# A change to a kernel

A Trainium2 kernel in raw Bass. Each change is traced through the code before it is run; then its result is given, and at the end why.

## The inputs

From the reference program:

~~~python
D_MODEL = 1024
BATCH = 1
SEQ = 2048
DEPTH = 1
DEC_BATCH = 8
DEC_SEQ = 4
PAST_LEN = 4096
PAGE_SIZE = 128
HEAD_DIM = 64
D_ATT = D_MODEL // 2
N_HEADS = D_ATT // HEAD_DIM
N_KV_HEADS = 2
IDX_HEADS = 4
IDX_DIM = 64
TOPK_MAX = 256
Q_BLOCK = 128
N_BUCKETS = 32
MAX_DISTANCE = 128
D_SSD = D_MODEL - D_ATT
SSD_HEAD_DIM = 64
SSD_HEADS = D_SSD // SSD_HEAD_DIM
SSD_GROUPS = 2
D_STATE = 64
CONV_W = 4
CONV_DIM = D_SSD + 2 * SSD_GROUPS * D_STATE
SSD_CHUNK = 128
N_EXPERT_GROUPS = 4
EXPERTS_PER_GROUP = 8
N_EXPERTS = N_EXPERT_GROUPS * EXPERTS_PER_GROUP
TOP_K_INNER = 2
D_EXPERT = D_MODEL // 2
ROW_BLOCK = 128
EPS = 1e-6
SPLIT_SIZES = (D_ATT, N_KV_HEADS * HEAD_DIM, N_KV_HEADS * HEAD_DIM, IDX_HEADS * IDX_DIM, IDX_DIM, IDX_HEADS, D_SSD, CONV_DIM, SSD_HEADS)
IN_DIM = D_ATT + 4 * N_KV_HEADS * HEAD_DIM // 2 + IDX_HEADS * IDX_DIM + IDX_DIM + IDX_HEADS + D_SSD + CONV_DIM + SSD_HEADS
kernel_name = 'hymba_dsa_ssd_hier_moe_step'
~~~

The reference program's inputs, by name, type and shape:

~~~text
x_prompt: float32 [1, 2048, 1024]
x_sample: float32 [8, 4, 1024]
cache_k: float32 [1, 320, 128, 2, 64]
cache_v: float32 [1, 320, 128, 2, 64]
cache_kidx: float32 [1, 320, 128, 64]
state_conv: float32 [1, 8, 3, 768]
state_ssm: float32 [1, 8, 8, 64, 64]
page_table: int32 [8, 32]
rel_bias: float32 [32, 8]
norm1_w: float32 [1, 1024]
w_in: float32 [1, 1024, 2380]
conv_w: float32 [1, 4, 768]
conv_b: float32 [1, 768]
dt_bias: float32 [1, 8]
a_log: float32 [1, 8]
d_skip: float32 [1, 8]
ssd_norm_w: float32 [1, 512]
w_out: float32 [1, 1024, 1024]
norm2_w: float32 [1, 1024]
w_router_group: float32 [1, 1024, 4]
b_router_group: float32 [1, 4]
w_router_expert: float32 [1, 1024, 32]
b_router_expert: float32 [1, 32]
w_gate: float32 [1, 32, 1024, 512]
w_up: float32 [1, 32, 1024, 512]
w_down: float32 [1, 32, 512, 1024]
norm_f_w: float32 [1024]
~~~

## The kernel

This version passes the check below. Parts that the changes do not touch are left out, as marked.

~~~python
from contextlib import ExitStack
import numpy as np
import concourse.bass as bass
from concourse import mybir
F32 = mybir.dt.float32
I32 = mybir.dt.int32
U32 = mybir.dt.uint32
BF16 = mybir.dt.bfloat16
ALU = mybir.AluOpType
ACT = mybir.ActivationFunctionType
AX = mybir.AxisListType
ds = bass.ds
P = 128
D = 1024
KD = D // P
SEQ = 2048
DEC_B, DEC_T = 8, 4
DEC = DEC_B * DEC_T
# ... lines 19 to 25 left out
HEADS, KVH, IDXH = 8, 2, 4
TOPK = 256
SSD_H, SSD_G, STATE = 8, 2, 64
CONV_DIM = 768
CT = CONV_DIM // P
XBC0, Z0, DT0 = 1604, 1092, 2372
IN_DIM = 2380
# ... lines 33 to 35 left out
EPS = 1e-6
# ... lines 37 to 41 left out
GROUP = 4
GW = GROUP * P
NG = TILES // GROUP
BUCKETS = 32
BITS = 31
FREE = 2
# ... lines 48 to 52 left out
def rel_bucket(dist):
    n = np.maximum(dist, 0)
    part = (np.log(np.maximum(n, 1).astype(np.float32) / np.float32(16)) / np.float32(np.log(8.0)) * np.float32(16))
    return np.where(n < 16, n, np.minimum(16 + part.astype(np.int32), 31))
def constants():
# ... lines 58 to 96 left out
    cols, at = {}, 0
# ... lines 98 to 100 left out
        cols[k] = (at, at + v.shape[1])
# ... lines 102 to 105 left out
ROWK = 8
PER = P * ROWK // PAGE
MG = NPAGE // PER
PSEG = PAST // MG
SEG = PSEG + DEC_T
def picks():
# ... lines 112 to 124 left out
    cols, at = {}, 0
    for k, v in p.items():
        cols[k] = (at, at + v.shape[1])
# ... lines 128 to 134 left out
class Alloc:
# ... lines 136 to 144 left out
    def sb(self, name, shape, dt=F32):
        return self.ctx.enter_context(self.nc.sbuf_tensor(f"{self.stage}_{name}", shape, dt))
    def ps(self, name, shape=(P, 512), dt=F32):
        return self.ctx.enter_context(self.nc.psum_tensor(f"{self.stage}_{name}", list(shape), dt))
    def sem(self, name):
        sem = self.nc.alloc_semaphore(name=f"{self.stage}_{name}")
# ... lines 151 to 154 left out
def bc(ap, shape):
    return ap.to_broadcast(list(shape))
# ... lines 157 to 168 left out
def project(nc, io, keep):
    with Alloc(nc, "pj") as a:
        w = a.sb("w", [P, KD, IN_DIM])
        x = a.sb("x", [P, GROUP, D])
        junk = keep["xs"][:, 0:D]
        xT = a.sb("xT", [P, KD, GW])
        stage = a.sb("stage", [P, 2, GW])
        qis = a.sb("qis", [P, 2, GW])
        xst = a.sb("xst", [P, 2, 3 + GW])
        halo = a.sb("halo", [P, CT, 3])
# ... lines 179 to 190 stand in the diff
        dk, ctail, scst = x[:, 2, 0:CONV_DIM], x[0:3 * CT, 1, 0:P], x[0:3 * DEC_B, 3, 0:CONV_DIM]
        dprod = x[:, 1, 2 * P:2 * P + CT * DEC].rearrange("p (m b t) -> p m b t", m=CT, t=DEC_T)
        sc, U, bits_i, ub, xb, cand, took, lo16, hi16, cnt, lim, need, low, zero = (keep["se"][n] for n in SEARCH)
        rb, rb31 = a.sb("rb", [BUCKETS, HEADS]), a.sb("rb31", [BUCKETS, HEADS])
# ... lines 195 to 197 left out
        vec = U[:, 0:HEADS * 384].rearrange("p (h c) -> p h c", c=384)
        rbb = sc[0:BUCKETS, 0:HEADS * P].rearrange("p (h c) -> p h c", c=P)
        tp = [a.ps(f"tp{n}") for n in range(2)]
        cm = [a.ps(f"cm{n}") for n in range(2)]
        rw = [a.ps(f"rw{n}") for n in range(2)]
# ... lines 203 to 211 stand in the diff
        rb_ok, vec_ok, vec_cp, skew_w, idx_ok, relu_ok = (a.sem(n) for n in ("rb_ok", "vec_ok", "vec_cp", "skew_w", "idx_ok", "relu_ok"))
        sc_ok, cand_ok, acnt_ok, mask_ok, mask_st = (a.sem(n) for n in ("sc_ok", "cand_ok", "acnt_ok", "mask_ok", "mask_st"))
        block = a.block()
        xp, xs = io["x_prompt"], io["x_sample"]
# ... lines 216 to 241 left out
            return (0, 1) if h else (2,)
        def by_scalar(h):
# ... lines 244 to 267 stand in the diff
                    sp.dma_start(io["mask"][GROUP * h + s][:, 0:keys(h, s)], row_of(h, s)).then_inc(mask_st, 16)
            for g in range(NG):
                if g == 3:
                    store_masks(1)
# ... lines 272 to 287 stand in the diff
                        sp.dma_start(io["qiT"][m][:, t0:t0 + GW], qis[:, m, :]).then_inc(qi_st, 16)
                for m in range(CT):
                    sp.wait_ge(silud, CT * g + m + 1)
                    sp.dma_start(io["xactT"][m, :, t0:t0 + GW], act[:, m % 2, :]).then_inc(act_out[m % 2], 16)
                for s in range(GROUP):
                    n = g * GROUP + s
                    r0 = n * P
                    sp.wait_ge(rw_free, FREE + n + 1)
# ... lines 296 to 298 left out
                    sp.wait_ge(z_free, FREE + n + 1)
# ... lines 300 to 304 left out
            sp.dma_start(io["conv_prompt"][0, 0].rearrange("j (m c) -> m j c", m=CT), ctail).then_inc(last_out, 16)
# ... lines 306 to 312 left out
            for i in range(2):
                sp.wait_ge(st_out[i], 16 * 2 * NG)
                sp.wait_ge(act_out[i], 16 * CT // 2 * NG)
# ... lines 316 to 320 left out
        @block.gpsimd
        def _(pool):
# ... lines 323 to 334 stand in the diff
                if n:
                    pool.wait_ge(conved_p, n)
                pool.tensor_copy(here[:, 0:3], halo[:, m, :])
                pool.wait_ge(cm_free, FREE + use_chunk(g, 8 + m) + 1)
                pool.drain()
                pool.tensor_copy(halo[:, m, :], here[:, GW:GW + 3])
                if n:
                    pool.wait_ge(act_out[m % 2], 16 * n)
                pool.tensor_scalar(dst, here[:, 0:GW], cw[:, m, 0:1], cw[:, m, 4:5], ALU.mult, ALU.add)
                for j in range(1, 4):
                    pool.tensor_scalar(tap[:], here[:, j:j + GW], cw[:, m, j:j + 1], None, ALU.mult)
                    pool.drain()
                    ins = pool.tensor_tensor(dst, dst, tap[:], ALU.add)
# ... lines 348 to 382 stand in the diff
                v.tensor_copy(here[:, 0:3], halo[:, m, :])
                v.wait_ge(cm_free, FREE + use_chunk(g, 8 + m) + 1)
                v.drain()
                v.tensor_copy(halo[:, m, :], here[:, GW:GW + 3])
# ... lines 387 to 389 left out
                v.tensor_scalar(dst, here[:, 0:GW], cw[:, m, 0:1], cw[:, m, 4:5], ALU.mult, ALU.add)
                for j in range(1, 4):
                    v.drain()
                    ins = v.scalar_tensor_tensor(dst, here[:, j:j + GW], cw[:, m, j:j + 1], dst, ALU.mult, ALU.add)
                ins.then_inc(conved_v, 1)
            def row_out(n, s, parts):
                v.wait_ge(rw_done, n + 1)
                if n >= GROUP:
                    v.wait_ge(row_out_st[s], 48 * (n // GROUP))
                src = rw[s % 2]
# ... lines 400 to 403 left out
                v.tensor_copy(keep["dtr"][0:parts, n, :], src[0:parts, 324:332]).then_inc(rw_free, 1)
# ... lines 405 to 413 left out
                        v.tensor_scalar(dst[:, P * s:wd], keep["before"], LOW, None, ALU.mult)
# ... lines 415 to 440 left out
            def steps(h, k0, k1):
                for k in range(k0, k1):
                    v.scalar_tensor_tensor(cand[:], ub[:], bits_i[:, k:k + 1], xb[:], ALU.bitwise_or, ALU.bitwise_xor)
                    v.drain().then_inc(cand_ok, 1)
                    count(h, by_vector(h), ALU.is_lt)
                    v.drain()
                    v.wait_ge(acnt_ok, BITS * h + k + 1)
                    v.tensor_tensor(took[:], cnt[:], lim[:], ALU.is_le)
                    v.drain()
                    shift = bits_i[:, BITS + 1 + k:BITS + 2 + k]
                    v.scalar_tensor_tensor(ub[:], took[:], shift, ub[:], ALU.logical_shift_left, ALU.bitwise_or)
                    v.drain()
            def masks(h):
                mine = slice(by_scalar(h)[0], GROUP)
                part = slice(0, GROUP - mine.start)
# ... lines 456 to 482 left out
                v.drain()
                for s in range(GROUP):
# ... lines 485 to 492 stand in the diff
            v.wait_ge(bits_in, 16 * 6)
# ... lines 494 to 500 stand in the diff
                        v.wait_ge(mask_st, 16 * GROUP * h)
                    for s in range(GROUP):
                        index_scores(h, s)
                    sign(h)
# ... lines 505 to 530 stand in the diff
            v.tensor_copy(dk[3 * DEC:P, 0:512], rw[0][3 * DEC:P, :]).then_inc(d_copied, 1)
            v.wait_ge(d_done, 2)
            v.tensor_copy(keep["V"][0:DEC, n, :], rw[0][DEC:2 * DEC, P:2 * P])
# ... lines 534 to 540 left out
            v.tensor_copy(xdec[:, :, :, 3:7], zp[1][:, 0:CT * DEC].rearrange("p (m b t) -> p m b t", m=CT, t=DEC_T))
            v.drain()
            xd = keep["xactd"][:].rearrange("p m (b t) -> p m b t", t=DEC_T)
            each = [P, CT, DEC_B, DEC_T]
# ... lines 545 to 555 left out
            assert last + 4 == LATE
        @block.scalar
        def _(act_e):
# ... lines 559 to 569 stand in the diff
                act_e.wait_ge(cm_done, u + 1)
                src = cm[u % 2][:]
                scale = 1.0
                if m < 4:
                    scale = HD ** -0.5
                    dst = stage[:, m % 2, :]
                    if 2 * g + m // 2:
                        act_e.wait_ge(st_out[m % 2], 16 * (2 * g + m // 2))
# ... lines 578 to 583 left out
                else:
                    q = CT * g + m - 8
                    if q >= 2:
                        act_e.wait_ge(conved_p if m % 2 else conved_v, q // 2)
                    dst = xst[:, m % 2, 3:3 + GW]
                act_e.activation(dst, src, ACT.Copy, scale=scale).then_inc(cm_free, 1)
            def silu(g, m):
                act_e.wait_ge(conved_p if m % 2 else conved_v, CT // 2 * g + m // 2 + 1)
                buf = act[:, m % 2, :]
                act_e.activation(buf, buf, ACT.Silu).then_inc(silud, 1)
            def z_copy(n, s):
                act_e.wait_ge(z_done, n + 1)
                if n >= 2:
                    act_e.wait_ge(z_out[s % 2], 16 * (n // 2))
                act_e.activation(zst[:, s % 2, :], zp[s % 2][:], ACT.Silu).then_inc(z_free, 1)
            def positive(h, s, kc):
                b = blocks_before(h, s, kc)
                for hd in range(IDXH):
                    act_e.wait_ge(idx_ok, IDXH * b + hd + 1)
                    if b:
                        act_e.wait_ge(sc_ok, IDXH * (b - 1) + hd + 1)
                    bank = (rw if hd < 2 else zp)[hd % 2]
                    act_e.activation(rl[:, hd, 0:width(h, s, kc)], bank[:, 0:width(h, s, kc)], ACT.Relu).then_inc(relu_ok, 1)
            def steps(h, k0, k1):
                for k in range(k0, k1):
                    act_e.wait_ge(cand_ok, BITS * h + k + 1)
                    for s in by_scalar(h):
# ... lines 611 to 617 stand in the diff
                    act_e.wait_ge(skew_w, 16 * HEADS)
                for m in range(14):
                    blocks = blocks_beside(g, m)
                    if h > 0 and (0, 0) in blocks:
                        act_e.wait_ge(mask_ok, GROUP * h)
                    for s, kc in blocks[0:1]:
                        positive(h, s, kc)
                    evac(g, CHUNKS[m])
                    for s, kc in blocks[1:]:
# ... lines 627 to 643 stand in the diff
            n = NG * GROUP
            act_e.wait_ge(d_done, 1)
            act_e.activation(dk[0:DEC, 0:512].rearrange("p (m g d) -> p g m d", g=2, d=HD), rw[0][0:DEC, :].rearrange("p (g m d) -> p g m d", g=2, d=HD), ACT.Copy,
                             scale=HD ** -0.5).then_inc(d_copied, 1)
            act_e.activation(keep["zd"][:], rw[0][2 * DEC:3 * DEC, :], ACT.Silu).then_inc(d_copied, 1)
            act_e.wait_ge(d_turned, 1)
            act_e.activation(keep["qTd"][:], zp[0][:, 0:4 * DEC].rearrange("p (m t) -> p m t", t=DEC), ACT.Copy)
            act_e.activation(keep["kT"][:, SEQ:TOK], tp[1][:, 0:DEC], ACT.Copy)
            act_e.activation(keep["qiTd"][:], tp[1][:, DEC:3 * DEC].rearrange("p (m t) -> p m t", t=DEC), ACT.Copy)
            act_e.activation(keep["kiT"][:, SEQ:TOK], tp[1][:, 3 * DEC:4 * DEC], ACT.Copy).then_inc(d_act, 1)
            act_e.wait_ge(d_conv, 1)
            act_e.activation(keep["xactd"][:], keep["xactd"][:], ACT.Silu).then_inc(d_act, 1)
        @block.tensor
# ... lines 657 to 670 stand in the diff
                if m == 7:
                    return (1024, 1024), HD
                return ({4: 512, 5: 768, 6: 768 + P}.get(m, XBC0 + (m - 8) * P),), P
            def chunk(g, m, width_, k0=0, k1=KD):
                u = use_chunk(g, m)
                starts, cols = chan_cols(m)
                if k0 == 0:
                    pe.wait_ge(cm_free, u + 1)
                for k in range(k0, k1):
                    for n, c0 in enumerate(starts):
                        mm = pe.matmul(cm[u % 2][cols * n:cols * n + cols, 0:width_], w[:, k, c0:c0 + cols], xT[:, k, 0:width_],
                                       start=(k == 0), stop=(k == KD - 1))
                if k1 == KD:
                    mm.then_inc(cm_done, 1)
            def index_products(h, s, kc):
                wd = width(h, s, kc)
                b = blocks_before(h, s, kc)
                for h0 in (0, 2):
                    if b:
                        pe.wait_ge(relu_ok, IDXH * (b - 1) + h0 + 2)
                    for hd in (h0, h0 + 1):
                        hs = slice(HD * (hd % 2), HD * (hd % 2) + HD)
                        bank = (rw if hd < 2 else zp)[hd % 2]
                        pe.matmul(bank[:, 0:wd], qis[hs, hd // 2, P * s:P * s + P], keep["kiT"][hs, GW * kc:GW * kc + wd],
                                  start=True, stop=True).then_inc(idx_ok, 1)
            def token_major(n, s, parts):
                pe.wait_ge(rw_free, n + 1)
                for c0, c1, o in ((512, 768, 0), (1024, Z0, 256), (DT0, IN_DIM, 324)):
                    for k in range(KD):
                        mm = pe.matmul(rw[s % 2][0:parts, o:o + c1 - c0], xT[:, k, s * P:s * P + parts], w[:, k, c0:c1],
                                       start=(k == 0), stop=(k == KD - 1))
                mm.then_inc(rw_done, 1)
                pe.wait_ge(z_free, n + 1)
# ... lines 704 to 722 stand in the diff
                for m in range(14):
                    if g == 0 and m == 0:
                        pe.wait_ge(w_q, 16 * KD)
                    if g == 0 and m == 4:
                        pe.wait_ge(w_a, 16 * KD)
# ... lines 728 to 737 stand in the diff
                if g:
                    pe.wait_ge(relu_ok, IDXH * blocks_before(g, 0, 0))
# ... lines 740 to 742 left out
            pe.wait_ge(cm_free, FREE + 14 * NG)
            pe.wait_ge(conved_v, CT // 2 * NG)
            pe.wait_ge(conved_p, CT // 2 * NG)
            pe.transpose(cm[0][0:3 * CT, 0:P], halo[:].rearrange("p m j -> p (m j)"), ident).then_inc(tail_t, 1)
            pe.wait_ge(sc_in, 16)
# ... lines 748 to 755 stand in the diff
                first = 4 - len(runs)
                for k in range(KD):
                    for t, (c0, c1) in enumerate(runs, first):
                        mm = pe.matmul(rw[bank][DEC * t:DEC * t + DEC, 0:c1 - c0], xT[:, k, 0:DEC], w[:, k, c0:c1], start=(k == 0), stop=(k == KD - 1))
                mm.then_inc(d_done, 1)
            pe.wait_ge(d_copied, 5)
            def turn_sample(out, at, t, c):
                q = slice(DEC * t, DEC * t + DEC)
                return pe.transpose(out[:, DEC * at:DEC * at + DEC], dk[q, c:c + P], ident[q, q])
# ... lines 765 to 772 left out
def ssd_prompt(nc, io, keep):
    with Alloc(nc, "sp") as a:
# ... lines 775 to 777 left out
        after = a.sb("after", [P, P])
        ident_b, mask_b = a.sb("ident_b", [P, P], BF16), a.sb("mask_b", [P, P], BF16)
        half = a.sb("half", [P, 2])
# ... lines 781 to 802 left out
        xs = a.sb("xs", [P, SSD_H, HD])
        cgrp = a.sb("cgrp", [P, NC, H2])
        y = a.sb("y", [P, 2, SSD_H, HD])
        junk = a.sb("junk", [P, 256])
        ssq = a.sb("ssq", [P, 2])
        ms = a.sb("ms", [P, 2])
        rstd = a.sb("rstd", [P, 2])
        yo_sb = a.sb("yo_sb", [P, 2, 512])
        S = a.sb("S", [P, H2, HD])
# ... lines 812 to 815 left out
        par_in, xa_in, z_in = a.sem("par_in"), [a.sem(f"xa_in{n}") for n in range(2)], [a.sem(f"z_in{n}") for n in range(2)]
        prep_v, prep_s, prep_pe = a.sem("prep_v"), a.sem("prep_s"), a.sem("prep_pe")
        turned, scaled, brow_ok, tri_ok, seg_ok, dec_ok, w_ok, yo_ok, yd_ok, st_ok, s_new, xs_ok, xd_ok, skipped, decayed, y_raw, sq_ok, ms_ok, pow_ok, y_ok, y_stored = (
            a.sem(n) for n in ("turned", "scaled", "brow_ok", "tri_ok", "seg_ok", "dec_ok", "w_ok", "yo_ok", "yd_ok", "st_ok",
# ... lines 820 to 824 left out
        def _(sp):
            sp.sem_inc(y_stored, 2)
            for t, name in ((dtb, "dt_bias"), (nega, "a_log"), (dskip, "d_skip"), (normw, "ssd_norm_w")):
                sp.dma_start(t[:], io[name][0:1, :].to_broadcast([P, t.shape[1]])).then_inc(par_in, 16)
            def load_rows(c):
                sp.dma_start(xa[:, c % 2], io["xactT"][:, :, c * P:(c + 1) * P].rearrange("m p t -> p m t")).then_inc(xa_in[c % 2], 16)
# ... lines 831 to 835 left out
            def store(c):
                sp.wait_ge(y_ok, c + 1)
                sp.dma_start(io["cat"][c * P:(c + 1) * P, 512:D], yo_sb[:, c % 2, :]).then_inc(y_sent[c % 2], 16)
            def stored(c):
                sp.wait_ge(y_sent[c % 2], 16 * (c // 2 + 1))
                sp.sem_inc(y_stored, 1)
            for c in range(NC):
                if 2 <= c < 2 + DEC_B:
                    b = c - 2
                    for half in range(2):
                        sp.dma_start(keep["raw"][:, b, half, :].rearrange("q (g n) -> q g n", g=2),
                                     io["state_ssm"][0, b].rearrange("(g c h) p n -> c (h p) g n", g=2, c=2)[half]).then_inc(keep["raw_in"], 16)
# ... lines 848 to 865 left out
        def _(pool):
            pool.memset(half[:], -0.5)
            pool.wait_ge(prep_v, 4)
            def triangle(c):
                pool.wait_ge(seg_ok, c + 1)
                pool.tensor_tensor(tridA[:], bc(keep["upto"].unsqueeze(1), [P, SSD_H, P]),
                                   bc(dA[:, ds(c, 1), :].squeeze(1).unsqueeze(2), [P, SSD_H, P]), ALU.mult).then_inc(tri_ok, 1)
            def power(c):
                pool.wait_ge(ms_ok, c + 1)
                pool.tensor_tensor(rstd[:], ms[:], half[:], ALU.pow).then_inc(pow_ok, 1)
            def skip(c):
# ... lines 877 to 879 left out
                pool.tensor_tensor(xD[:], xs[:], bc(dskip[:].unsqueeze(2), [P, SSD_H, HD]), ALU.mult).then_inc(xd_ok, 1)
            def decay_state(c):
                pool.wait_ge(yo_ok, c + 1)
                pool.tensor_tensor(S[:], S[:], bc(cgrp[:, ds(c, 1), :].squeeze(1).unsqueeze(2), [P, H2, HD]), ALU.mult).then_inc(decayed, 1)
            triangle(0)
            triangle(1)
            pool.wait_ge(par_in, 64)
# ... lines 887 to 899 left out
        def _(s):
# ... lines 901 to 910 left out
            def decays(c, half):
                s.wait_ge(seg_ok, c + 2)
                s.wait_ge(yd_ok, max(c, 1) if isinstance(c, int) else c)
                for n in range(2):
                    s.activation(dec[:, half, 4 * n:4 * n + 4, :], seg[n][:].rearrange("p (h i) -> p h i", i=P), ACT.Exp).then_inc(dec_ok, 1)
# ... lines 916 to 922 left out
            def squares(c, b):
                for g in range(2):
                    s.drain()
                    if g == 0:
                        s.wait_ge(y_raw, c + 1)
                    s.activation(junk[:], y[:, b, 4 * g:4 * g + 4, :], ACT.Square, accum_out=ssq[:, g:g + 1]).then_inc(sq_ok, 1)
# ... lines 929 to 948 left out
            v.tensor_copy(ident_b[:], keep["ident"])
# ... lines 950 to 1042 left out
        def _(pe):
            ident = keep["ident"]
# ... lines 1045 to 1059 left out
            def turn(c, j, b):
                pe.wait_ge(xa_in[b], 16 * j + 16)
                if not (isinstance(c, int) and c == 0):
                    pe.wait_ge(w_ok, 2 * c)
                    pe.wait_ge(xs_ok, c)
                for m in range(4):
                    pe.transpose(px[:, m * P:(m + 1) * P], xa[:, b, m, :], ident)
                pe.transpose(pb[b][:, 0:P], xa[:, b, 4, :], ident)
                for g in range(SSD_G):
                    gs = slice(HD * g, HD * g + HD)
                    if g:
                        pe.drain()
                    mm = pe.matmul(pb[b][:, P + g * P:2 * P + g * P], xa[gs, b, 4, :], xa[gs, b, 5, :], start=True, stop=True)
                mm.then_inc(turned, 1)
# ... lines 1074 to 1108 left out
PSEG = PAST // 4
# ... lines 1110 to 1119 left out
def ssd_sample(nc, io, keep):
    with Alloc(nc, "sd") as a:
# ... lines 1122 to 1127 left out
        S = a.sb("S", [P, B8, 256])
# ... lines 1129 to 1143 left out
        junk, ssq, ms, rstd = a.sb("junk", [R, 256]), a.sb("ssq", [R, 2]), a.sb("ms", [R, 2]), a.sb("rstd", [R, 2])
        tb = [a.ps(f"tb{n}") for n in range(4)]
        px, pb, pg, pyo = (a.ps(n) for n in ("px", "pb", "pg", "pyo"))
        par_in, prep_v, smalls, sums, rows_ok, seg_ok, s_turned, s_copied, exps, segexp, scaled, w_ok, yo_ok, yd_ok, st_ok, s_new, y_raw, sq_ok, ms_ok, pow_ok, y_ok, o_turned, o_copied, pick_in, pt_in, idx_ok, cand_ok, acnt_ok, y_half = (
            a.sem(n) for n in ("par_in", "prep_v", "smalls", "sums", "rows_ok", "seg_ok", "s_turned", "s_copied", "exps", "segexp",
                               "scaled", "w_ok", "yo_ok", "yd_ok", "st_ok", "s_new", "y_raw", "sq_ok", "ms_ok", "pow_ok", "y_ok", "o_turned",
                               "o_copied", "pick_in", "pt_in", "idx_ok", "cand_ok", "acnt_ok", "y_half"))
# ... lines 1151 to 1179 left out
            pool.tensor_tensor(rstd[:], ms[:], keep["half"][0:R, 0:2], ALU.pow).then_inc(pow_ok, 1)
# ... lines 1181 to 1289 left out
        def _(pe):
            ident = keep["ident"]
# ... lines 1292 to 1337 left out
def score_sample(nc, io, keep):
    with Alloc(nc, "ss") as a:
# ... lines 1340 to 1381 left out
        def _(s):
            def steps(k0, k1):
                for k in range(k0, k1):
                    s.wait_ge(sm["cand_ok"], k + 1 - K0)
                    for i in range(MINE, GROUP):
                        s.activation(hits[i][:, 0:keys(i)], row_of(i), ACT.Sign, bias=cand[:, i:i + 1].bitcast(F32), scale=-1.0, accum_out=cnt[:, i:i + 1])
                    s.drain().then_inc(sm["acnt_ok"], 1)
# ... lines 1389 to 1407 left out
        def _(v):
# ... lines 1409 to 1434 left out
            def steps(k0, k1):
                for k in range(k0, k1):
                    v.scalar_tensor_tensor(cand[:], ub[:], bits_i[:, LATE + k:LATE + k + 1], xb[:], ALU.bitwise_or, ALU.bitwise_xor)
                    v.drain().then_inc(sm["cand_ok"], 1)
                    count(range(MINE), ALU.is_lt)
                    v.drain()
                    v.wait_ge(sm["acnt_ok"], k + 1 - K0)
                    v.tensor_tensor(took[:], cnt[:], lim[:], ALU.is_le)
                    v.drain()
                    v.scalar_tensor_tensor(ub[:], took[:], bits_i[:, BITS + 1 + LATE + k:BITS + 2 + LATE + k], ub[:], ALU.logical_shift_left, ALU.bitwise_or)
                    v.drain()
# ... lines 1446 to 1487 left out
        def _(pe):
            ident = keep["ident"]
# ... lines 1490 to 1492 left out
            def turn(b):
                pe.wait_ge(kid_in[b], 16 * MG)
                for m in range(MG):
                    if MG * b + m >= 2:
                        pe.wait_ge(sm["t_cp"], MG * b + m - 1)
                    for j in range(4):
                        mm = pe.transpose(TB[m % 2][:, j * P:(j + 1) * P], kid[:, b, m, j * P:(j + 1) * P], ident)
                    mm.then_inc(sm["t_ok"], 1)
# ... lines 1501 to 1566 left out
def attend_prompt(nc, io, keep):
    with Alloc(nc, "ap") as a:
# ... lines 1569 to 1577 left out
        L = a.sb("L", [P, 2, 2, SEQ])
        PT = a.sb("PT", [P, 2, SEQ])
        zero = a.sb("zero", [P, 1])
        last = a.sb("last", [P, 2, 2, 512])
# ... lines 1582 to 1586 left out
        R = a.sb("R", [P, 512])
# ... lines 1588 to 1596 left out
        part, dcand, dtook = a.sb("part", [P, 1]), a.sb("dcand", [P, 1], I32), a.sb("dtook", [P, 1], I32)
        dub, dxb = keep["ub"], keep["xb"]
        par_in, bias_in, relu_ok, sc_ok, near_ok, masked = (a.sem(n) for n in ("par_in", "bias_in", "relu_ok", "sc_ok", "near_ok", "masked"))
# ... lines 1600 to 1727 left out
        def _(s_):
# ... lines 1729 to 1747 left out
            for u, (i, c) in enumerate(order):
# ... lines 1749 to 1753 left out
                for e in range(2):
# ... lines 1755 to 1758 left out
                    s_.activation(L[:, u % 2, e, 0:n], L[:, u % 2, e, 0:n], ACT.Exp, bias=nm[:, h:h + 1],
                                  accum_out=rs[:, i % 2, h:h + 1]).then_inc(exp_ok, 1)
# ... lines 1761 to 1787 left out
                    v.tensor_scalar(dst[:, P * s:w], keep["before"], LOW, None, ALU.mult)
# ... lines 1789 to 1859 left out
                v.tensor_scalar(rl[:].rearrange("p h n -> p (h n)")[:, 0:SEG], keep["xs"][:], dcand[:].bitcast(F32), None, ALU.is_ge, ALU.add, accum_out=part[:]).then_inc(part_ok, 1)
# ... lines 1861 to 1936 left out
        def _(pe):
            ident = keep["ident"]
# ... lines 1939 to 1958 left out
            def turn(i, c, e, k):
                u = PAIRS * i + c
                o, w = blocks(i)[k]
                t = block0[i] + (2 * c + e) * len(blocks(i)) + k
                if k == 0:
                    pe.wait_ge(exp_ok, 2 * u + e + 1)
                if t >= 2:
                    pe.wait_ge(pt_ok, t - 1)
                for j in range(0, w, P):
                    mm = pe.transpose(TB[t % 2][:, j:j + P], L[:, u % 2, e, o + j:o + j + P], ident)
                mm.then_inc(tp_ok, 1)
# ... lines 1970 to 2004 left out
def attend_sample(nc, io, keep):
    with Alloc(nc, "as") as a:
        B, T = DEC_B, DEC_T
        R = HEADS * T
# ... lines 2009 to 2011 left out
        L = a.sb("L", [P, SEG])
# ... lines 2013 to 2030 left out
        part, need, low, off = (a.sb(n, [P, 1]) for n in ("part", "need", "low", "off"))
# ... lines 2032 to 2082 left out
        def _(s):
            for m in range(MG):
                for n in range(2):
                    dst, src = keys_out(s, n, 0, m)
                    s.activation(dst, src, ACT.Copy).then_inc(sm[f"kt_cp{n}"], 1)
            for b in range(B):
                if b + 1 < B:
                    s.wait_ge(sm["s_ok"], b + 1)
                    for m in range(2):
                        dst, src = keys_out(s, 1, b + 1, m)
# ... lines 2093 to 2099 left out
                if b + 1 < B:
                    for m in range(2, MG):
                        dst, src = keys_out(s, 1, b + 1, m)
# ... lines 2103 to 2108 left out
        def _(v):
# ... lines 2110 to 2140 left out
            for b in range(B):
# ... lines 2142 to 2146 left out
                if b + 1 < B:
                    for m in range(2):
                        dst, src = keys_out(v, 0, b + 1, m)
# ... lines 2150 to 2156 left out
                if b + 1 < B:
                    for m in range(2, MG):
                        dst, src = keys_out(v, 0, b + 1, m)
# ... lines 2160 to 2177 left out
        def _(pe):
            ident = keep["ident"]
# ... lines 2180 to 2182 left out
            def turn(b, m, n):
                if m == 0 and n == 0:
                    pe.wait_ge(k_in[b % 2], 16 * MG * (b // 2 + 1))
                if MG * b + m:
                    pe.wait_ge(sm[f"kt_cp{n}"], MG * b + m)
                for k in range(4):
                    mm = pe.transpose(TB[n][:, k * P:(k + 1) * P], K[:, b % 2, m, (4 * n + k) * P:(4 * n + k + 1) * P], ident)
                mm.then_inc(sm["k_t"], 1)
# ... lines 2191 to 2218 left out
            for b in range(B):
# ... lines 2220 to 2239 left out
                for n in range(2):
                    for k in range(4):
                        src = L[:, 0:PSEG].rearrange("p (q k) -> p k q", k=ROWK)[:, 4 * n + k, :]
# ... lines 2243 to 2261 left out
def mix_out(nc, io, keep):
    with Alloc(nc, "mo") as a:
# ... lines 2264 to 2277 left out
        junk = a.sb("junk", [P, D])
        ones = a.sb("ones", [P, P])
        ssq, ms, rstd, gsum, ngm, ex, s1 = (a.sb(n, [P, 1]) for n in ("ssq", "ms", "rstd", "gsum", "ngm", "ex", "s1"))
# ... lines 2281 to 2300 left out
        tp = a.ps("tp")
# ... lines 2302 to 2306 left out
        c_in, s_in, x_in, q_in, st = ([a.sem(f"{n}{i}") for i in range(2)] for n in ("c_in", "s_in", "x_in", "q_in", "st"))
# ... lines 2308 to 2322 left out
        xp = io["x_prompt"][0]
        xs = io["x_sample"].rearrange("b t d -> (b t) d")
# ... lines 2325 to 2383 left out
                pool.tensor_tensor(rstd[:], ms[:], keep["half"][:, 0:1], ALU.pow).then_inc(sm["pow_ok"], 1)
            pool.wait_ge(sm["ms_ok"], NT)
            pool.tensor_tensor(rstd[0:DEC, :], ms[0:DEC, :], keep["half"][0:DEC, 0:1], ALU.pow).then_inc(sm["pow_ok"], 1)
# ... lines 2387 to 2408 left out
        def _(v):
# ... lines 2410 to 2464 left out
            def turn_cat(t, par):
                groups = rows_of(t) // 32
# ... lines 2467 to 2470 left out
            def step(t, par, project, turn, route):
                if project and not (isinstance(t, int) and t == TILES):
                    turn_cat(t + 1, 1 - par)
                if route:
                    groups = rows_of(t - 2) // 32
# ... lines 2476 to 2602 left out
        xT = a.sb("xT", [P, KD, 2, 32])
# ... lines 2604 to 2608 left out
        pgu, ph, py = a.ps("pgu"), a.ps("ph"), a.ps("py")
# ... lines 2610 to 2748 left out
def combine(nc, io, keep):
    with Alloc(nc, "co") as a:
        NT, NB = TILES + 1, 4
        h, ya, yb, o = (a.sb(n, [P, NB, D]) for n in ("h", "ya", "yb", "o"))
        junk = a.sb("junk", [P, D])
        nf = a.sb("nf", [P, D])
        ssq, ms, rstd = (a.sb(n, [P, NB]) for n in ("ssq", "ms", "rstd"))
        par_in, mixed, sq_ok, ms_ok, pow_ok, o_ok = (a.sem(n) for n in ("par_in", "mixed", "sq_ok", "ms_ok", "pow_ok", "o_ok"))
# ... lines 2757 to 2787 left out
                pool.tensor_tensor(rstd[r, n:n + 1], ms[r, n:n + 1], keep["half"][r, 0:1], ALU.pow).then_inc(pow_ok, 1)
# ... lines 2789 to 2857 left out
def trunk_step(nc, io, stages=99):
    for name, shape in SCRATCH.items():
# ... lines 2860 to 2863 left out
        keep = {
            "const": a.sb("const", [P, CONST.shape[1]]),
            "kT": a.sb("kT", [P, TOK]), "kiT": a.sb("kiT", [P, TOK]), "V": a.sb("V", [P, TILES + 1, P]),
            "widx": a.sb("widx", [P, TILES + 1, IDXH]), "dtr": a.sb("dtr", [P, TILES + 1, SSD_H]),
            "xactd": a.sb("xactd", [P, CT, DEC]), "qTd": a.sb("qTd", [P, 4, DEC]), "qiTd": a.sb("qiTd", [P, 2, DEC]),
            "zd": a.sb("zd", [DEC, 512]), "dt": a.sb("dt", [P, TILES + 1, SSD_H]), "dA": a.sb("dA", [P, TILES + 1, SSD_H]),
            "gate": a.sb("gate", [P, TILES + 1, 2]), "slot": a.sb("slot", [P, 2 * (TILES + 1)], I32), "blocks": a.sb("blocks", [1, NEXP + 1], I32),
            "half": a.sb("half", [P, 32]),
        }
        keep["xs"], keep["idx"] = a.sb("xs", [P, SEG]), a.sb("idx", [P, DEC_B, MG], I32)
# ... lines 2874 to 2929 left out
    io, arrays = {}, {}
# ... lines 2931 to 2933 left out
        io[name] = nc.dram_tensor(f"in_{name}", arr.shape, _mybir.dt.from_np(arr.dtype), kind="ExternalInput").ap()
    for name, arr in (("const", CONST), ("pick", PICK), ("keyrow", KEYROW), ("bitrow", BITROW)):
        arrays[f"in_{name}"] = arr
        io[name] = nc.dram_tensor(f"in_{name}", arr.shape, _mybir.dt.from_np(arr.dtype), kind="ExternalInput").ap()
    for name, shape in OUTPUTS:
        io[name] = nc.dram_tensor(f"out_{name}", shape, _mybir.dt.float32, kind="ExternalOutput").ap()
# ... lines 2940 to 2942 left out
~~~

## The check

Each version is built for the chip and then run in the instruction-level simulator with its race detector on. The run must end, and the outputs must be finite and agree with the reference within bounds. A version can fail by a data race, a semaphore race, a deadlock, NaN or inf, wrong values, a read of memory that it has not written, or a refusal by the build. The simulator fills memory that was never written with NaN and refuses most reads of bytes that still belong to an earlier tile. The race detector takes semaphore waits and drains, with what follows from them, as order. Queue order serves between TensorE's matmuls and transposes, except in the row-tile case below; on another engine it does not order a compute instruction's write after an earlier compute instruction's read, whatever the distance. It also counts as data races, when nothing orders them, two engines on one PSUM bank and 32-partition quadrant, reads included; two matmuls from different row tiles of one tiling mode into one bank and quadrant; and two Pool instructions in which different Q7 cores both read or both write the same 16 partitions, the cores being counted from each operand's start partition. A wait on an engine's compute instruction covers its earlier compute instructions. Most reads of SBUF or PSUM bytes last written under another tensor's name are refused, padding included.

## Change 1, to the kernel above

~~~diff
--- before.py
+++ after.py
@@ -179,12 +179,12 @@
         act = a.sb("act", [P, 2, GW])
         rows = a.sb("rows", [P, GROUP, P])
         zst = a.sb("zst", [P, 2, 512])
-        n1 = a.sb("n1", [P, KD])
+        n1 = a.sb("n1", [P, D // 4])
         cw = a.sb("cw", [P, CT, 5])
-        ssq = a.sb("ssq", [P, GROUP])
-        ms = a.sb("ms", [P, GROUP])
-        rstd = a.sb("rstd", [P, GROUP])
-        half = a.sb("half", [P, GROUP])
+        ssq = a.sb("ssq", [P, 4 * GROUP])
+        ms = a.sb("ms", [P, 4 * GROUP])
+        rstd = a.sb("rstd", [P, 4 * GROUP])
+        half = a.sb("half", [P, 4 * GROUP])
         kid = a.sb("kid", [P, GROUP, HD])
         tap = a.sb("tap", [P, GW])
         xdec = tap[:, 0:CT * 7 * DEC_B].rearrange("p (m b j) -> p m b j", m=CT, j=7)
@@ -203,9 +203,9 @@
         zp = [a.ps(f"zp{n}") for n in range(2)]
         w_q, w_a, w_b, par_in, sc_in, bits_in = (a.sem(n) for n in ("w_q", "w_a", "w_b", "par_in", "sc_in", "bits_in"))
         x_in = [a.sem(f"x_in{s}") for s in range(GROUP)]
-        names = ("sq", "mean", "powd", "normed", "turned", "xt_ready", "cm_done", "cm_free", "conved_v", "conved_p", "silud", "rw_done", "rw_free",
+        names = ("sq", "summed", "mean", "powd", "normed", "turned", "xt_ready", "cm_done", "cm_free", "conved_v", "conved_p", "silud", "rw_done", "rw_free",
                  "z_done", "z_free", "st_turned", "st_copied", "d_done", "d_copied", "d_turned", "d_act", "d_conv", "tail_t", "tail_ok", "last_out", "qi_st")
-        (sq, mean, powd, normed, turned, xt_ready, cm_done, cm_free, conved_v, conved_p, silud, rw_done, rw_free,
+        (sq, summed, mean, powd, normed, turned, xt_ready, cm_done, cm_free, conved_v, conved_p, silud, rw_done, rw_free,
          z_done, z_free, st_turned, st_copied, d_done, d_copied, d_turned, d_act, d_conv, tail_t, tail_ok, last_out, qi_st) = (a.sem(n) for n in names)
         st_out, act_out, z_out = ([a.sem(f"{n}{i}") for i in range(2)] for n in ("st_out", "act_out", "z_out"))
         row_out_st = [a.sem(f"row_st{s}") for s in range(GROUP)]
@@ -244,24 +244,28 @@
             return (2, 3) if h else (3,)
         @block.sync
         def _(sp):
+            def load_rows(s, src):
+                groups = src.shape[0] // 32
+                for q in range(4):
+                    sp.dma_start(x[32 * q:32 * q + 32, s, 0:256 * groups].rearrange("p (h c) -> p h c", h=groups),
+                                 src[:, 256 * q:256 * q + 256].rearrange("(h i) c -> i h c", i=32)).then_inc(x_in[s], 16)
             for s in range(GROUP):
-                sp.dma_start(x[:, s, :], xp[0, s * P:(s + 1) * P, :]).then_inc(x_in[s], 16)
+                load_rows(s, xp[0, s * P:(s + 1) * P, :])
             sp.dma_start(rb[:], io["rel_bias"]).then_inc(par_in, 16)
             sp.dma_start(rb31[:], io["rel_bias"][BUCKETS - 1:BUCKETS, :].to_broadcast([BUCKETS, HEADS])).then_inc(par_in, 16)
-            sp.dma_start(n1[:], io["norm1_w"][0].rearrange("(k p) -> p k", p=P), allow_slow_non_contiguous=True).then_inc(par_in, 16)
+            for q in range(4):
+                sp.dma_start(n1[32 * q:32 * q + 32, :], io["norm1_w"][0:1, 256 * q:256 * q + 256].to_broadcast([32, D // 4])).then_inc(par_in, 16)
+            w_rows = io["w_in"][0].rearrange("(q k j) c -> k q j c", q=4, j=32)
             for k in range(KD):
-                sp.dma_start(w[:, k, 0:512], io["w_in"][0, k * P:(k + 1) * P, 0:512]).then_inc(w_q, 16)
+                sp.dma_start(w[:, k, 0:512], w_rows[k][:, :, 0:512]).then_inc(w_q, 16)
             for k in range(KD):
-                sp.dma_start(w[:, k, 512:Z0], io["w_in"][0, k * P:(k + 1) * P, 512:Z0]).then_inc(w_a, 16)
+                sp.dma_start(w[:, k, 512:Z0], w_rows[k][:, :, 512:Z0]).then_inc(w_a, 16)
             for j in range(4):
                 sp.dma_start(cw[:, :, j], io["conv_w"][0, j].rearrange("(m p) -> p m", p=P), allow_slow_non_contiguous=True).then_inc(bits_in, 16)
             sp.dma_start(cw[:, :, 4], io["conv_b"][0].rearrange("(m p) -> p m", p=P), allow_slow_non_contiguous=True).then_inc(bits_in, 16)
             sp.dma_start(bits_i[:], io["bitrow"]).then_inc(bits_in, 16)
             for k in range(KD):
-                sp.dma_start(w[:, k, Z0:IN_DIM], io["w_in"][0, k * P:(k + 1) * P, Z0:IN_DIM]).then_inc(w_b, 16)
-            sp.wait_ge(vec_cp, HEADS)
-            for h in range(HEADS):
-                sp.dma_start(io["skew"][h].rearrange("(q c) -> q c", c=384), vec[:, h, :]).then_inc(skew_w, 16)
+                sp.dma_start(w[:, k, Z0:IN_DIM], w_rows[k][:, :, Z0:IN_DIM]).then_inc(w_b, 16)
             def store_masks(h):
                 for s in range(GROUP):
                     sp.wait_ge(mask_ok, GROUP * h + s + 1)
@@ -272,16 +276,20 @@
                 for s in range(GROUP):
                     n = (g + 1) * GROUP + s
                     if g + 1 < NG:
-                        sp.wait_ge(turned, 2 * (n - GROUP + 1))
-                        sp.dma_start(x[:, s, :], xp[0, n * P:(n + 1) * P, :]).then_inc(x_in[s], 16)
+                        sp.wait_ge(turned, n - GROUP + 1)
+                        load_rows(s, xp[0, n * P:(n + 1) * P, :])
                 if g + 1 == NG:
-                    sp.wait_ge(turned, 2 * NG * GROUP)
-                    sp.dma_start(x[0:DEC, 0, :], xs.rearrange("b t d -> (b t) d")).then_inc(x_in[0], 16)
+                    sp.wait_ge(turned, NG * GROUP)
+                    load_rows(0, xs.rearrange("b t d -> (b t) d"))
                     sp.dma_start(scst, io["state_conv"][0].rearrange("b j c -> (b j) c")).then_inc(sc_in, 16)
                 t0 = g * GW
                 for m in range(4):
                     sp.wait_ge(cm_free, FREE + use_chunk(g, m) + 1)
                     sp.dma_start(io["qT"][m][:, t0:t0 + GW], stage[:, m % 2, :]).then_inc(st_out[m % 2], 16)
+                if g == 0:
+                    sp.wait_ge(vec_cp, HEADS)
+                    for h in range(HEADS):
+                        sp.dma_start(io["skew"][h].rearrange("(q c) -> q c", c=384), vec[:, h, :]).then_inc(skew_w, 16)
                 if g + 1 == NG:
                     sp.wait_ge(cm_free, FREE + use_chunk(g, 6) + 1)
                     for m in range(2):
@@ -323,12 +331,18 @@
             pool.memset(half[:], -0.5)
             pool.memset(halo[:], 0.0).then_inc(powd, 1)
             pool.wait_ge(powd, 1)
-            def normalise(g, parts, subs):
+            def powers(g, cols):
                 pool.wait_ge(mean, g + 1)
-                pool.tensor_tensor(rstd[0:parts, :], ms[0:parts, :], half[0:parts, :], ALU.pow).then_inc(powd, 1)
+                pool.tensor_tensor(rstd[:, 0:cols], ms[:, 0:cols], half[:, 0:cols], ALU.pow).then_inc(powd, 1)
                 pool.wait_ge(powd, g + 2)
+            def normalise(g, subs, groups):
+                powers(g, 4 * (subs - 1) + groups)
+                each = [P, groups, D // 4]
                 for s in range(subs):
-                    pool.tensor_scalar(x[0:parts, s, :], x[0:parts, s, :], rstd[0:parts, s:s + 1], None, ALU.mult).then_inc(normed, 1)
+                    here = x[:, s, 0:256 * groups].rearrange("p (h c) -> p h c", h=groups)
+                    pool.tensor_tensor(here, here, bc(rstd[:, 4 * s:4 * s + groups].unsqueeze(2), each), ALU.mult)
+                    pool.drain()
+                    pool.tensor_tensor(here, here, bc(n1[:].unsqueeze(1), each), ALU.mult).then_inc(normed, 1)
             def conv(g, m):
                 n = CT // 2 * g + m // 2
                 here, dst = xst[:, m % 2, :], act[:, m % 2, :]
@@ -348,35 +362,34 @@
                     if j < 3:
                         pool.drain()
                 ins.then_inc(conved_p, 1)
-            normalise(0, P, GROUP)
+            powers(0, 4 * GROUP)
+            pool.wait_ge(par_in, 16 * 6)
             pool.wait_ge(bits_in, 16 * 6)
             for g in range(NG):
                 for m in range(1, CT, 2):
+                    if m == CT - 1:
+                        normalise(g + 1, GROUP if g + 1 < NG else 1, 4 if g + 1 < NG else 1)
                     conv(g, m)
-                if g + 1 < NG:
-                    normalise(g + 1, P, GROUP)
-            normalise(NG, DEC, 1)
         @block.vector
         def _(v):
             v.memset(ssq[:], 0.0).then_inc(normed, 1)
             v.memset(cnt[:], 0.0)
             v.memset(zero[:], 0.0)
-            v.wait_ge(par_in, 16 * 3)
+            v.wait_ge(par_in, 16 * 6)
             v.tensor_tensor(rb[:], rb[:], rb31[:], ALU.subtract)
             v.drain()
             v.tensor_copy(rbb, bc(rb[:].unsqueeze(2), [BUCKETS, HEADS, P])).then_inc(rb_ok, 1)
-            v.sem_inc(xt_ready, FREE)
             v.sem_inc(rw_free, FREE)
-            def means(g, parts, n):
-                v.wait_ge(sq, n)
-                v.tensor_scalar(ms[0:parts, :], ssq[0:parts, :], 1.0 / D, EPS, ALU.mult, ALU.add).then_inc(mean, 1)
-            def turned_out(g, parts, subs):
-                for s in range(subs):
-                    for hf in range(2):
-                        v.wait_ge(turned, 2 * (g * GROUP + s) + hf + 1)
-                        v.tensor_tensor(xT[:, 4 * hf:4 * hf + 4, s * P:s * P + parts],
-                                        tp[hf][:].rearrange("p (k t) -> p k t", t=P)[:, :, 0:parts],
-                                        bc(n1[:, 4 * hf:4 * hf + 4].unsqueeze(2), [P, 4, parts]), ALU.mult).then_inc(xt_ready, 1)
+            def means(g, cols):
+                v.wait_ge(summed, g + 1)
+                v.tensor_scalar(ms[:, 0:cols], tp[0][:, 0:cols], 1.0 / D, EPS, ALU.mult, ALU.add).then_inc(mean, 1)
+            def turn(g, s, groups):
+                if g:
+                    v.wait_ge(normed, 1 + (g - 1) * GROUP + s + 1)
+                    v.wait_ge(z_done, (g - 1) * GROUP + s + 1)
+                v.transpose(xT[:, :, s * P:s * P + 32 * groups].rearrange("p k (h i) -> p h k i", i=32),
+                            x[:, s, 0:256 * groups].rearrange("p (h k j) -> p h k j", h=groups, j=32)).then_inc(turned, 1)
+                v.sem_inc(xt_ready, 1)
             def conv(g, m):
                 n = CT // 2 * g + m // 2
                 here = xst[:, m % 2, :]
@@ -485,8 +498,14 @@
                     n = keys(h, s)
                     drop_mask(v, row_of(h, s), cand[:, s:s + 1].bitcast(F32), need[:, s:s + 1], low[:, s:s + 1],
                               eq[:, 0:n], cum[:, 0:n], bc(zero[:], [P, n])).then_inc(mask_ok, 1)
-            means(0, P, GROUP)
-            turned_out(0, P, GROUP)
+            means(0, 4 * GROUP)
+            v.wait_ge(powd, 2)
+            for s in range(GROUP):
+                for h in range(4):
+                    here = x[:, s, 256 * h:256 * h + 256]
+                    v.scalar_tensor_tensor(here, here, rstd[:, 4 * s + h:4 * s + h + 1], n1[:], ALU.mult, ALU.mult)
+                v.drain()
+                turn(0, s, 4)
             for h in range(HEADS):
                 v.wait_ge(vec_ok, h + 1)
                 v.tensor_copy(vec[:, h, :], zp[h % 2][:, 0:384]).then_inc(vec_cp, 1)
@@ -494,7 +513,6 @@
             for g in range(NG):
                 h = g - 1
                 if g:
-                    turned_out(g, P, GROUP)
                     if g == 3:
                         masks(h - 1)
                     if h:
@@ -505,26 +523,29 @@
                 for m in range(14):
                     if g:
                         steps(h, *steps_beside(g, m))
+                    if m == 9:
+                        means(g + 1, 4 * GROUP if g + 1 < NG else 1)
                     if m in (9, 11, 13):
                         conv(g, m - 9)
                 if g == 1:
                     masks(h)
-                if g + 1 < NG:
-                    means(g + 1, P, (g + 2) * GROUP)
                 for s in range(GROUP):
                     row_out(g * GROUP + s, s, P)
+                    if s and g + 1 < NG:
+                        turn(g + 1, s - 1, 4)
+                    if s == 2 and g + 1 == NG:
+                        turn(NG, 0, 1)
                     if g:
                         steps(h, *steps_rows(g, s))
+                if g + 1 < NG:
+                    turn(g + 1, GROUP - 1, 4)
             v.wait_ge(conved_p, CT // 2 * NG)
             v.wait_ge(tail_t, 1)
             v.tensor_copy(ctail, cm[0][0:3 * CT, 0:P]).then_inc(tail_ok, 1)
             v.wait_ge(st_turned, 1)
             v.tensor_copy(xdec[:, :, :, 0:3], cm[1][:, 0:CT * 3 * DEC_B].rearrange("p (m b j) -> p m b j", m=CT, j=3)).then_inc(st_copied, 1)
-            means(NG, DEC, NG * GROUP + 1)
             last = sum(BESIDE[NG - 1]) + sum(ROWS[NG - 1])
-            steps(NG - 2, last, last + 2)
-            turned_out(NG, DEC, 1)
-            steps(NG - 2, last + 2, last + 4)
+            steps(NG - 2, last, last + 4)
             n = NG * GROUP
             v.wait_ge(d_done, 1)
             v.tensor_copy(dk[DEC:2 * DEC, 0:512], rw[0][DEC:2 * DEC, :])
@@ -559,11 +580,13 @@
             act_e.wait_ge(normed, 1)
             act_e.sem_inc(cm_free, FREE)
             act_e.sem_inc(z_free, FREE)
-            def squares(g, parts, subs):
+            def squares(g, subs, groups):
                 for s in range(subs):
                     act_e.drain()
-                    act_e.wait_ge(x_in[s], 16 * g + 16)
-                    act_e.activation(junk[0:parts, :], x[0:parts, s, :], ACT.Square, accum_out=ssq[0:parts, s:s + 1]).then_inc(sq, 1)
+                    act_e.wait_ge(x_in[s], 64 * g + 64)
+                    for h in range(groups):
+                        part = slice(256 * h, 256 * h + 256)
+                        act_e.activation(junk[:, part], x[:, s, part], ACT.Square, accum_out=ssq[:, 4 * s + h:4 * s + h + 1]).then_inc(sq, 1)
             def evac(g, m):
                 u = use_chunk(g, m)
                 t0 = GW * g
@@ -611,7 +634,7 @@
                         act_e.activation(hits[s][:, 0:keys(h, s)], row_of(h, s), ACT.Sign, bias=cand[:, s:s + 1].bitcast(F32),
                                          scale=-1.0, accum_out=cnt[:, s:s + 1])
                     act_e.drain().then_inc(acnt_ok, 1)
-            squares(0, P, GROUP)
+            squares(0, GROUP, 4)
             for g in range(NG):
                 h = g - 1
                 if g == 1:
@@ -627,17 +650,16 @@
                         positive(h, s, kc)
                     if m >= 10:
                         silu(g, m - 10)
+                    if m == 4:
+                        squares(g + 1, GROUP if g + 1 < NG else 1, 4 if g + 1 < NG else 1)
                     if g:
                         steps(h, *steps_beside(g, m))
                 silu(g, CT - 2)
                 silu(g, CT - 1)
-                if g + 1 < NG:
-                    squares(g + 1, P, GROUP)
                 for s in range(GROUP):
                     z_copy(g * GROUP + s, s)
                     if g:
                         steps(h, *steps_rows(g, s))
-            squares(NG, DEC, 1)
             last = sum(BESIDE[NG - 1]) + sum(ROWS[NG - 1])
             steps(NG - 2, last, last + 2)
             steps(NG - 2, last + 2, last + 4)
@@ -657,14 +679,15 @@
         def _(pe):
             pe.wait_ge(keep["const_in"], keep["const_n"])
             ident = keep["ident"]
-            def turn(n, s, parts):
-                pe.wait_ge(normed, n + 2)
-                for hf in range(2):
-                    pe.wait_ge(xt_ready, 2 * n + hf + 1)
-                    for k in range(4):
-                        mm = pe.transpose(tp[hf][:, k * P:k * P + parts], x[0:parts, s, (4 * hf + k) * P:(4 * hf + k + 1) * P],
-                                          ident[0:parts, 0:parts])
-                    mm.then_inc(turned, 1)
+            def sums(g, cols):
+                pe.wait_ge(sq, 4 * GROUP * g + cols)
+                if g:
+                    pe.wait_ge(mean, g)
+                pe.matmul(tp[0][:, 0:cols], keep["same_row"], ssq[:, 0:cols], start=True, stop=True).then_inc(summed, 1)
+            def bias_rows(h):
+                if h >= 2:
+                    pe.wait_ge(vec_cp, h - 1)
+                pe.matmul(zp[h % 2][:, 0:384], rbb[:, h, :], keep["bucket_prompt"][0:BUCKETS, :], start=True, stop=True).then_inc(vec_ok, 1)
             def chan_cols(m):
                 if m < 4:
                     return (HD * m, 256 + HD * m), HD
@@ -704,19 +727,12 @@
                 for k in range(KD):
                     mm = pe.matmul(zp[s % 2][0:parts, :], xT[:, k, s * P:s * P + parts], w[:, k, Z0:XBC0], start=(k == 0), stop=(k == KD - 1))
                 mm.then_inc(z_done, 1)
+            sums(0, 4 * GROUP)
             pe.wait_ge(rb_ok, 1)
-            for h in range(HEADS):
-                if h >= 2:
-                    pe.wait_ge(vec_cp, h - 1)
-                pe.matmul(zp[h % 2][:, 0:384], rbb[:, h, :], keep["bucket_prompt"][0:BUCKETS, :], start=True, stop=True).then_inc(vec_ok, 1)
-                if h == 1:
-                    for s in range(GROUP):
-                        turn(s, s, P)
+            bias_rows(0)
+            bias_rows(1)
             for g in range(NG):
-                if g:
-                    for s in range(GROUP):
-                        turn(g * GROUP + s, s, P)
-                pe.wait_ge(xt_ready, (g + 1) * (2 * GROUP) + FREE)
+                pe.wait_ge(xt_ready, (g + 1) * GROUP)
                 if g:
                     pe.wait_ge(rw_free, FREE + GROUP * g)
                     pe.wait_ge(z_free, FREE + GROUP * g)
@@ -728,10 +744,16 @@
                     if g == 0 and m == 8:
                         pe.wait_ge(w_b, 16 * KD)
                     blocks = blocks_beside(g, m)
+                    if m == 8:
+                        sums(g + 1, 4 * GROUP if g + 1 < NG else 1)
                     chunk(g, CHUNKS[m], GW, 0, KD // 2)
+                    if g == 0 and m < 3:
+                        bias_rows(2 * m + 2)
                     for s, kc in blocks[0:1]:
                         index_products(g - 1, s, kc)
                     chunk(g, CHUNKS[m], GW, KD // 2, KD)
+                    if g == 0 and m < 3:
+                        bias_rows(2 * m + 3)
                     for s, kc in blocks[1:]:
                         index_products(g - 1, s, kc)
                 pe.wait_ge(vec_cp, HEADS)
@@ -748,8 +770,7 @@
             for m in range(CT):
                 mm = pe.transpose(cm[1][:, 3 * DEC_B * m:3 * DEC_B * (m + 1)], scst[:, m * P:(m + 1) * P], ident[0:3 * DEC_B, 0:3 * DEC_B])
             mm.then_inc(st_turned, 1)
-            turn(n, 0, DEC)
-            pe.wait_ge(xt_ready, 2 * n + 2 + FREE)
+            pe.wait_ge(xt_ready, n + 1)
             pe.wait_ge(rw_free, FREE + n)
             pe.wait_ge(z_free, FREE + n)
             for bank, runs in ((0, ((0, 512), (512, 1024), (Z0, XBC0), (XBC0, XBC0 + 512))), (1, ((1024, Z0), (DT0, IN_DIM), (XBC0 + 512, DT0)))):
~~~

### Trace

1. Hunks in order.
- Allocations: `n1` becomes [128,256]; `ssq`, `ms`, `rstd`, `half` become [128,16]; new semaphore `summed`.
- SP: `load_rows` issues four DMAs per slot into 32-partition blocks of `x` (`x_in` +64). `n1` takes four broadcasts (`par_in` total 96). `w` rows are permuted. The skew stores move into g == 0, after the `qT` stores. Reloads wait `turned >= n - GROUP + 1`.
- Pool: `powers`, a new `normalise`, called before `conv(g, 5)`.
- DVE: `means` reads `tp[0]`; `turn` is `v.transpose` then `v.sem_inc(xt_ready, 1)`; group 0 is scaled on DVE; the `FREE` preload of `xt_ready` goes.
- ACT: `squares` per 256 columns, called at m == 4.
- PE: transposes go; `sums` writes `tp[0]` with `keep["same_row"]`; `bias_rows` is interleaved; new `xt_ready` counts.

2. Layout. `x[32q+i, s, 256h+c]` holds row 32h+i, column 256q+c. With c = 32k+j, the 32×32 block transpose gives `xT[32q+j, k, s*P+32h+i]` = feature 256q+32k+j. `w_rows` "(q k j) c -> k q j c" with q=4, j=32, k=8 puts that same feature on partition 32q+j of `w[:, k]`. `n1[32q+i, c]` is the weight of 256q+c. The contraction indices agree.

3. `keep["same_row"]` is a new name. `constants()` and the filling of `keep` are among the lines left out, so its writer cannot be traced.

4. Space. `n1` grows by 992 bytes per partition and the four statistics tiles by 48 each, 1184 in all. Lines 195 to 197 and part of `keep` are left out; the total cannot be formed.

5. `x_in`: load g brings a slot to 64g+64, matching `act_e.wait_ge(x_in[s], 64 * g + 64)`. The sample load also issues four DMAs: `x_in[0]` reaches 320 = 64·4+64. Slot 0's reload waits `turned >= 1`, which follows `summed`, `sq >= 16` and so the previous wait on `x_in`. Each wait is for the full count.

6. `sq`, `summed`, `mean`, `powd`. `sums(0,16)` waits 16, `sums(1,16)` 32, `sums(4,1)` 65 = 4·16+1. `means(g)` waits `summed >= g+1`. `tp[0]` is rewritten only after `pe.wait_ge(mean, g)`. Is `ssq` overwritten by `squares(g+1)` before `sums(g)` has read it? The `x_in` wait follows `turned`, which follows `normed` or `powd`, `mean`, `summed`. Closed by that chain. `ms` rewritten by `means(g+1)` lies behind `summed`, `sq`, `x_in`, `turned` and so behind `powers(g)`. `rstd` rewritten by `powers(1)` lies behind `mean >= 2`, a later DVE instruction than the scaling reads. `junk[:, part]` is disjoint across h, and the drain separates the slots.

7. `normed`: 1 from the memset, 2 to 5 from `normalise(1)`. `turn(1,0)` waits 1+0+0+1 = 2, `turn(1,3)` 5, `turn(4,0)` 1+12+1 = 14 = 1+12+1 increments. `z_done` 1 for `turn(1,0)` covers PE's earlier reads of `xT`; `turn(4,0)` waits 13, token tile 12, the last reader of columns 0:32. `pool.drain()` stands between the two in-place multiplies, and all Pool operands start at partition 0.

8. `xt_ready`. Before the change the increment rode on the writer: `v.tensor_tensor(xT...).then_inc(xt_ready, 1)`. Now:
`v.transpose(xT[...], x[...]).then_inc(turned, 1)`
`v.sem_inc(xt_ready, 1)`.
No drain stands between them. The Trainium skill, PSUM — Partial Sum Buffer, states that a sequencer-only instruction waits only for earlier instructions to be dispatched, so an increment on it is no completion signal; it belongs on the producer or on a drain. The counts agree: 4 per group, PE waits 4, 8, 12, 16, then n+1 = 17. Does the value 4 order the transposes?
- s = 0: drain, transpose 0, increment 1.
- s = 1: four scalings, `v.drain()` (finishes transpose 0), transpose 1, increment 2.
- s = 2 and s = 3 alike: transposes 1 and 2 are finished by the following drains.
- Transpose 3, writing `xT[:, :, 384:512]`, is followed directly by increment 4 with no drain.

9. Does another PE wait cover transpose 3 before the first read? After `pe.wait_ge(xt_ready, 4)` PE runs `chunk(0, CHUNKS[0], GW, 0, 4)`, reading `xT[:, k, 0:512]` for k = 0 to 3. Its waits so far:
- `const_in` and `w_q`: DMAs.
- `sq >= 16`: ACT.
- `rb_ok >= 1`: a DVE copy issued before the transposes.
- `cm_free >= u+1`: met by the `FREE` preload for the first two uses.
- `bias_rows(0)` and `(1)` wait on nothing.
PE never waits on `turned`; only SP does, and the `w_q` DMAs are issued before SP's first `turned` wait. The first wait on a later DVE instruction is `pe.wait_ge(vec_cp, 1)` in `bias_rows(2)`, which the new code places after that half chunk. In the old code the `vec_cp` waits were irrelevant here because `xt_ready` fired on completion. Lines 728 to 737 stand in the diff and add no wait. The DVE write of `xT[:, 0:4, 384:512]` and the PE read of it have no order between them: a data race, on every schedule, whatever the `w_q` loads delay in time.

10. The same gap recurs. `turn(1,3)` ends group 0 with increment 8; PE then waits `rw_free >= FREE + 4`, from `row_out(3)`, issued before turns (1,2) and (1,3), so neither is covered. `turn(4,0)` is followed by `row_out(15)`, and `rw_free >= FREE + n` covers that one.

11. Deadlock. SP's `vec_cp >= 8` now follows the `qT` stores of m = 0 to 3; PE issues `bias_rows(2)` to `(7)` at m = 0 to 2, needing `vec_cp` up to 6, which DVE gives after the turns. `squares(1)` at m == 4 needs reloads behind `turned` 1 to 4, already given. `sums(1)` at m == 8 needs only ACT at m = 4. DVE's `means` at m == 9 needs PE at m == 8; `conv(g, 0)` follows it. Pool's `normalise(g+1)` precedes `conv(g, 5)` and needs `mean`, which does not depend on Pool. For g ≥ 1, ACT's `squares` at m == 4 needs SP at the head of trip g, behind stores of trip g−1 only. The block and step schedules are left out; the printed lines show no cycle.

12. Operand legality. `v.transpose` is SBUF to SBUF in 32×32 blocks with three free dims per side. `sums` writes 16 columns, or 1, of one bank. `scalar_tensor_tensor` inputs all start at partition 0. The `w` loads pair a [4,32,c] source with 128 partitions; how the builder treats that is not in the printed lines, and the Trainium skill does not say.

13. Weighing. Layout and counts close. The unseen `same_row` and the reshaped operands leave a refusal possible but not shown. The fault that the printed lines show is the bare `v.sem_inc(xt_ready, 1)`: the fourth transpose of group 0 is unordered against the first matmuls of `chunk`, early in the first stage and independent of timing. The forecast is a data race on `xT` between DVE and PE.

Verdict before the run: it fails with a data race (chance of passing: 7 in 100).

### Result

The version failed with a data race.

~~~text
RaceCondition: Single-core race (core 0)
READ(pj_xT) without proper synchronization with prior op WRITE(pj_xT) which is DVE instruction #28, but this READ is only synchronized with DVE instructions through #27.
Prior Instruction I-737 : DVE StreamTranspose out=[dt.float32@pj_xT_set+384:[[4096, 128], [32, 4], [512, 8], [1, 32]]] in=[dt.float32@pj_x_set+3072:[[4096, 128], [1, 1024]]]  update:S[pj_turned]++1
Current Instruction I-3417 :  PE Matmult wait:S[pj_cm_free]>=1 out=[dt.float32@pj_cm0_set:[[512, 64], [1, 512]]] in=[dt.float32@pj_xT_set:[[4096, 128], [1, 512]], dt.float32@pj_w_set:[[19040, 128], [1, 64]]] start_tensor_calc=True stop_tensor_calc=False tile_size=(128, 64) tile_position=(0, 0) 
~~~

## Trying a fix

Steps 8 and 9 found it: DVE #28, I-737, is transpose 3, writing `pj_xT_set+384`; PE I-3417 is the first `chunk` matmul, ordered only through #27. The increment must follow completion, so it moves onto a drain inside `turn`, which also closes step 10's gap.

~~~diff
--- before.py
+++ after.py
@@ -390,5 +390,5 @@
                 v.transpose(xT[:, :, s * P:s * P + 32 * groups].rearrange("p k (h i) -> p h k i", i=32),
                             x[:, s, 0:256 * groups].rearrange("p (h k j) -> p h k j", h=groups, j=32)).then_inc(turned, 1)
-                v.sem_inc(xt_ready, 1)
+                v.drain().then_inc(xt_ready, 1)
             def conv(g, m):
                 n = CT // 2 * g + m // 2
~~~

The drain finishes each transpose before `xt_ready` rises, and the counts 4, 8, 12, 16 and 17 stay as they are. No wait and no allocation is added, so no new deadlock or space risk arises. The remaining risk is a fault hidden behind the early race: `same_row`, whose filling is left out, the aliased slots of `x`, or wrong values from the new layout. The printed chains close, which weighs towards a pass. Chance of passing: 84 in 100.

The patched version passed the check.

The run confirms that the increment on a drain closes the race in the simulator; the patched version was not run on a chip. The patch cures the fault and keeps the change and its counts. The gap of step 10 lies in the same helper, so no other place needs mending, though no run tested that gap alone.

## Why change 1 failed

The Trainium skill, PSUM — Partial Sum Buffer, gives the deciding rule: a sequencer-only instruction waits only for the dispatch of earlier ones, so an increment on it does not signal completion, while one on a drain does. Before the change the increment rode on the writer of `xT`. By the same rule PE on a chip could read stale `xT`; the `w_q` wait may hide it in group 0, but nothing guarantees that (not run).

The trace in hindsight. Steps 8 and 9 decided it and named the pair in the message. One phrase in step 9 is false as worded: those lines "add no wait". They add waits on `sq` and `mean` in `sums` and on `vec_cp` in `bias_rows`; none precedes the first matmul, so the finding stands. Two phrases in step 11 are also false as worded: `mean` does depend on earlier Pool work (through `sq`, `x_in`, `turned` and then `powd` or `normed`, the chain of step 6), and at g == 3 the reload also stands behind `store_masks(1)`, not only behind the stores of trip g−1. In the same step, "needs only ACT at m = 4" leaves out `pe.wait_ge(mean, g)` in `sums`, which for `sums(1)` was met before group 0 was scaled. Step 3 calls `same_row` a new name, but no hunk fills it, so lines left out of the kernel above already do; only its use in `project` is new. None of these bears on the race.

The recurrence in step 10 is absent from the patched version, where `xt_ready` reaches 8 on a drain that stands behind turns (1,2) and (1,3). Steps 3, 4, 11 and 12 rested on left-out lines. The patched version keeps `same_row`, the larger tiles, the `w_rows` loads and the new schedule, and its pass settles those doubts for the check only.

To carry over. When a change moves a ready signal from `.then_inc` on the writing instruction to a separate `sem_inc`, check whether a drain between the last write and the `sem_inc`, the writing engine's own wait there on an increment that rides on the write, or a consumer's wait on an increment that rides on the write, on a later engine instruction of the same engine or on a later drain, covers the last write before the first read. Run the final loop trip by hand, since a drain inside the loop that stands before the write covers only the earlier trips.
